# A change to a kernel

A Trainium2 kernel in raw Bass. Each change is traced through the code before it is run; then its result is given, and at the end why.

## The inputs

From the reference program:

~~~python
D_MODEL = 1024
BATCH = 1
SEQ = 256
DEPTH = 2
GRID_W = 64
CTX_LEN = 256
N_EVEN = (DEPTH + 1) // 2
N_ODD = DEPTH // 2
EPS = 1e-6
A_CH = D_MODEL // 2
CONV_K = 31
B_CH = D_MODEL // 2
B_HEADS = 8
B_HD = B_CH // B_HEADS
CHUNK = 128
IN_E = 2 * A_CH + 2 * B_CH
QK_NOPE = 128
QK_ROPE = 64
V_HD = 128
MLA_HEADS = D_MODEL // V_HD
Q_RANK = 384
KV_RANK = 256
IN_O = Q_RANK + KV_RANK + QK_ROPE
ROPE_AXIS = QK_ROPE // 2
ROPE_FREQS = ROPE_AXIS // 2
ROPE_BASE = 10000.0
Q_BLOCK = 128
ATTN_SCALE = (QK_NOPE + QK_ROPE) ** -0.5
D_FF = 2816
N_EXPERTS = 8
TOP_K = 2
D_EXPERT = 3584
DEPTH_2 = 1
HEAD_DIM = 64
ATTN_SCALE_2 = HEAD_DIM ** -0.5
SWA_HEADS = 8
SWA_KV_HEADS = 2
SWA_WINDOW = 128
SWA_Q = SWA_HEADS * HEAD_DIM
SWA_KV = SWA_KV_HEADS * HEAD_DIM
SSM_WIDTH = 512
SSM_GROUP = 16
SSM_GROUPS = SSM_WIDTH // SSM_GROUP
SSM_STATE = 64
DT_MIN = 0.001
DT_MAX = 0.1
MOBA_HEADS = 8
MOBA_KV_HEADS = 2
MOBA_BLOCK = 256
MOBA_TOPK = 3
MOBA_Q_CHUNK = 64
MOBA_Q = MOBA_HEADS * HEAD_DIM
def setup_inputs(seed=0):
    out = dict(first_inputs(seed))
    for name, value in second_inputs(seed + 1).items():
        if name != "x":
            out[name + "_2"] = value
    return out
def setup_inputs(seed=0):
    import zlib
    import numpy as np
    out = dict(_drawn_inputs(seed))
    spreads = {}
    factors = {'e_conv_b': 8.0,
     'e_ln_a_g': 7.093,
     'e_ln_a_b': 7.167,
     'e_ln_v_g': 8.0,
     'e_ln_v_b': 8.0,
     'e_b_s': 8.0,
     'o_g_q': 8.0,
     'o_g_kv': 8.0,
     'norm_mix_2': 5.911,
     'sinks_2': 77.425,
     'lam_re_2': 64.0,
     'lam_im_2': 37.52,
     'log_step_2': 39.384,
     'b_re_2': 52.28,
     'b_im_2': 53.024,
     'c_re_2': 52.872,
     'c_im_2': 51.68,
     'norm_ffn_2': 8.721,
     'norm_final_2': 22.541}
    for name, (base, spread) in spreads.items():
        noise = np.random.default_rng([zlib.crc32(name.encode()), seed]).standard_normal(out[name].shape)
        drawn = base * np.exp(spread * noise) if base else spread * noise
        out[name] = __import__('jax').numpy.asarray(drawn.astype(out[name].dtype))
    for name, factor in factors.items():
        out[name] = (out[name] * factor).astype(out[name].dtype)
    return out
~~~

## The kernel

This version passes the check below. Parts that the changes do not touch are left out, as marked.

~~~python
from contextlib import ExitStack
from dataclasses import dataclass
import numpy as np
import concourse.bass as bass
from concourse import mybir
F32 = mybir.dt.float32
F32R = mybir.dt.float32r
I32 = mybir.dt.int32
ALU = mybir.AluOpType
ACT = mybir.ActivationFunctionType
AX = mybir.AxisListType.X
P = 128
D = 1024
T = 256
KT = D // P
DEPTH = 2
EPS = 1e-6
CONV_K = 31
PAD = CONV_K // 2
# ... lines 20 to 23 left out
MLA_SCALE = (NOPE + ROPE) ** -0.5
# ... lines 25 to 48 left out
SLOT = 4096
N_ADA = 24
# ... lines 51 to 54 left out
UP_WIDE = 1024
# ... lines 56 to 76 left out
class Group:
# ... lines 78 to 88 left out
        out, at = [], 0
# ... lines 90 to 117 left out
    def cross(self, block, p):
        small = self.small_parts()
        return block * len(small) + small.index(p)
# ... lines 121 to 128 left out
def one(first, widths, up1, up3, turn, down, gathered=(0, 1), put_parts=None):
# ... lines 130 to 138 left out
def before(count, n=len(GROUPS)):
# ... lines 140 to 153 left out
ADA_FIRST = 4
ADA_PART = 4
COL_GROUPS = 4
Z_GROUPS = 16
def taps_after(m):
    first, last = (max(0, 2 * CONV_K * (n - 3) // (Z_GROUPS - 5)) for n in (m, m + 1))
    return range(first, last)
def ada_after(m):
    first, last = (ADA_FIRST + max(0, (N_ADA - ADA_FIRST) * (n - 2) // (Z_GROUPS - 2)) for n in (m, m + 1))
# ... lines 163 to 174 left out
B_SPLIT = 4
# ... lines 176 to 185 left out
QUARTER, SPLIT = SLOT // 4, 4
# ... lines 187 to 198 left out
F2_PAIRS = FF2 // 256
F2_FIRST = 2
FF2_TILED, SUM_BEHIND = 2, 4
REGION = 28288
def columns(sizes):
    at, out = 0, {}
# ... lines 205 to 216 left out
NORMS = [(KT, 2, True), (KT, 2, True), (KT, 2, True), (2, 2, False), (3, 1, False), (KT, 1, True),
         (KT, 2, False), (KT, 1, False), (KT, 1, False)]
# ... lines 219 to 224 stand in the diff
def by_set(n):
    return KT if n > N_MIX1 else 0
def h_before(n):
    return tiles_before(n) + by_set(n)
def scaled_before(n):
    return sum(kt for kt, _, mod in NORMS[:n] if mod) + by_set(n)
# ... lines 231 to 247 left out
def build(nc, A, out):
    with ExitStack() as ctx:
        def sb(name, *shape, dt=F32):
            return ctx.enter_context(nc.sbuf_tensor(name, list(shape), dt))
        def sem(name):
            return ctx.enter_context(nc.semaphore(name))
# ... lines 254 to 258 left out
        s_mixer_in = sem("mixer_in")
        s_ones_ready = sem("ones_ready")
# ... lines 261 to 267 stand in the diff
        s_ada_row = sem("ada_row")
        s_ada_cols = sem("ada_cols")
# ... lines 270 to 272 left out
        s_norm_std = sem("norm_std")
# ... lines 274 to 288 left out
        s_cat_hi = sem("cat_hi")
        s_out_hi = sem("out_hi")
# ... lines 291 to 297 stand in the diff
        s_v_std = sem("v_std")
        s_v_ln = sem("v_ln")
# ... lines 300 to 367 left out
        s_ht_ready = sem("ht_ready")
        s_he_ready = sem("he_ready")
# ... lines 370 to 376 stand in the diff
        s_ssm_f = sem("ssm_f")
        s_ssm_expanded = sem("ssm_expanded")
# ... lines 379 to 399 left out
        s_tile_ready = sem("tile_ready")
        s_n_lo_ready = sem("n_lo_ready")
# ... lines 402 to 408 stand in the diff
        s_diag_ready = sem("diag_ready")
        w_in = [s_w_in0, s_w_in1, s_w_in2]
        place_in = [s_place_in0, s_place_in1, s_place_in2, s_place_in3, s_place_in4, s_place_in5, s_place_in6,
                    s_place_in7, s_place_in8, s_place_in9, s_place_in10, s_place_in11, s_place_in12, s_place_in13]
        psum = ctx.enter_context(nc.psum_tensor("psum", [P, 8, 512], F32))
        def bank(b):
            return psum[:, b, :]
        def bank2(b):
            return psum[:, b, :].rearrange("p (s t) -> p s t", s=2)
        with nc.sbuf_tensor("ring", [P, RING, SLOT], F32) as ring:
            pass
        ring_r = sb("ring_r", P, RING, SLOT, dt=F32R)
        X = sb("X", P, 2, KT, T)
        with nc.sbuf_tensor("H", [P, 2, KT, T], F32) as H:
# ... lines 423 to 426 left out
        ones = sb("ones", P, P)
        mod = sb("mod", P, DEPTH, 48, 2)
        gain = sb("gain", P, 4, KT, 2)
        rstd = sb("rstd", P, 2, 512)
        warm = sb("warm", P, 1)
        gain12 = sb("gain12", P, KT)
        silu_c = sb("silu_c", P, KT, 32)
# ... lines 434 to 460 left out
        with nc.sbuf_tensor("region", [P, REGION], F32) as region:
            pass
        region_r = sb("region_r", P, REGION, dt=F32R)
        def reg(at, *shape):
            return placed(region, at, shape)
        def reg_r(at, *shape):
            return placed(region_r, at, shape)
        sq = reg(0, KT, 512)
        apad = reg(4096, 4, 2, T + 2 * PAD)
# ... lines 470 to 524 left out
        y_T = reg(10240, KT, T)
# ... lines 526 to 547 left out
        ssm_w = reg(12288, 2, 2, T)
        ssm_t = reg(13312, 2, 2, T)
# ... lines 550 to 559 stand in the diff
        qa_hi, qm_hi = reg_r(25600, 4, T), reg_r(26624, 4, T)
# ... lines 561 to 567 stand in the diff
                v = v.rearrange("p (a b) -> p a b", a=shape[0])
            return v
# ... lines 570 to 610 left out
        def cols(w, c, n, rows=None):
# ... lines 612 to 614 left out
        def _(sp):
# ... lines 616 to 680 left out
            def half(e, m, p, count):
                place = half_place(p)
                if m < UP_HALVES:
                    block, mat, ks = up_half(m)
                    w = A["o_exp_w3" if mat else "o_exp_w1"][0, e]
                    dst = place.rearrange("p (k n) -> p k n", k=len(ks))
                    src = cols(w, UP_WIDE * block, 2 * sub_block(block), (P * ks[0], P * ks[-1] + P))
                else:
                    at = 256 * (m - UP_HALVES)
                    dst = place
                    src = A["o_exp_w2"][0, e, at:at + 256, :].rearrange("(p two) n -> p (two n)", two=2)
# ... lines 692 to 722 left out
            def put_in2(n, dst, src):
                sp.dma_start(dst, src).then_inc(w_in[n % RING], 16)
# ... lines 725 to 742 left out
            for q in range(8):
                if q == 0:
                    sp.wait_ge(s_br_ready, 32)
                elif q < RING:
                    sp.wait_ge(s_tile_ready, 4 * q)
# ... lines 748 to 753 left out
            for k in range(0, KT, 2):
                sp.wait_ge(s_h_ready, h_before(N_END2) + k + 2)
                sp.dma_start(out[:, T * k:T * k + 2 * T], H[:, 0, k:k + 2, :].rearrange("p k t -> p (k t)")).then_inc(s_out_stored, 16)
            sp.wait_ge(s_out_stored, 64)
        @block.tensor
        def _(pe):
            def group(dst, pairs, arriving=False):
                for i, (lhsT, rhs) in enumerate(pairs):
                    if arriving:
                        pe.wait_ge(s_h_ready, h_before(N_MIX2) + KT + i + 1)
                    mm = pe.matmul(dst, lhsT, rhs, start=(i == 0), stop=(i == len(pairs) - 1))
                return mm
            def product(out, parts, start, stop):
                for n, (a_hi, a_lo, b_hi, b_lo) in enumerate(parts):
                    first, last = start and n == 0, stop and n == len(parts) - 1
                    pe.matmul(out, a_hi, b_hi, start=first, stop=False)
# ... lines 770 to 775 stand in the diff
                if n:
                    pe.wait_ge(s_norm_std, n)
                together, count = FOLDED.get(n, (1, 0))
                if count:
                    pe.wait_ge(s_folded, count)
                ks = [0] + list(range(together, kt))
# ... lines 782 to 787 stand in the diff
                for _ in range(products):
                    pe.matmul(bank(b), ones[:, :], const[:, 0:512], start=True, stop=True)
# ... lines 790 to 796 stand in the diff
                pe.wait_ge(w_in[c % RING], landed(c))
                if r == 0 and s >= len(ADA_BANKS):
                    pe.wait_ge(s_ada_row, s - len(ADA_BANKS) + 1)
                w, b = slot(c, 2), ADA_BANKS[s % len(ADA_BANKS)]
                for k in range(2):
                    for g in range(COL_GROUPS):
# ... lines 803 to 813 left out
            pe.wait_ge(s_norm_std, 1)
# ... lines 815 to 865 left out
            for q in range(8):
# ... lines 867 to 876 left out
                for i in range(4):
                    c = slice(i * P, (i + 1) * P)
                    for k in range(2):
                        at = 4 * half + 2 * kk + k
                        mm = product(bank(4 * n + i), [(w[:, k, c], v[:, k, c], cat_hi[:, at, :], cat_lo(at))],
                                     q in (0, 2) and k == 0, q in (5, 7) and k == 1)
                    if q in (5, 7):
                        mm.then_inc(s_residual_ready, 1)
                if q < 4:
# ... lines 886 to 892 stand in the diff
                    pe.wait_ge(s_ffn_free, 2 * c + i + 1)
                    for u in range(FU_PAIR):
                        pe.wait_ge(s_ffn_lo, 8 * c + FU_PAIR * i + u + 1)
                        if cs == 0 and i == 0:
                            pe.wait_ge(s_h_ready, h_before(N_FFN0) + 2 * u + 2)
# ... lines 898 to 922 left out
            for i in range(4):
                t = slice(P * i, P * i + P)
                for k in range(FT - DOWN_TILED, FT):
                    u = FU_UP + FU_DOWN + k
                    mm = product(bank(i), [(fw_hi[:, u % SPLIT, t], fw_lo[:, u % SPLIT, t],
# ... lines 928 to 934 stand in the diff
                        pe.wait_ge(s_h_ready, h_before(N_MIX1) + k + 1)
                    mm = pe.matmul(bank(3 + i)[:, 0:T], slot(CH_Q, KT, Q_RANK)[:, k, i * P:(i + 1) * P], H[:, 0, k, :],
# ... lines 937 to 943 left out
            for i in range(2):
                for k in range(KT):
                    if i == 0:
                        pe.wait_ge(s_h_ready, h_before(N_MIX1) + KT + k + 1)
# ... lines 948 to 960 left out
            for h in range(MLA_HEADS):
                if h == 2:
                    pe.wait_ge(s_lat_sb, 6)
                    pe.wait_ge(s_norm_std, N_Q + 1)
# ... lines 965 to 972 left out
            def token_values(i):
# ... lines 974 to 978 left out
                rows = slice((t % 2) * P, (t % 2 + 1) * P)
# ... lines 980 to 1020 left out
            for u in range(0, UNITS + 4, 2):
                if u < UNITS:
# ... lines 1023 to 1027 left out
                    for v in (u, u + 1):
                        h, q0 = mla_unit(v)
                        rows = slice(64 * (h % 2), 64 * (h % 2) + 64)
# ... lines 1031 to 1085 left out
            def gather(g, grp):
                pe.wait_ge(s_select_ready, g + 1)
                cap = grp.cap()
                per = grp.per_bank()
# ... lines 1090 to 1286 left out
            def scores(a):
                q, k, _, rows, g = head_parts(a)
# ... lines 1289 to 1299 left out
            def values(a):
                _, _, v, rows, g = head_parts(a)
# ... lines 1302 to 1370 left out
            for i in range(8):
# ... lines 1372 to 1375 left out
                group(bank(i)[:, 0:T], [(slot(n)[:, k, c:c + P], mixed[:, k, :]) for k in range(KT)]).then_inc(s_tile_ready, 1)
            def ff1(c, cs):
                for i in range(2):
                    b = 2 * ((2 * cs + i) % 3)
                    pe.wait_ge(s_ff1_free, 2 * c + i + 1)
                    for u in range(2):
                        pe.wait_ge(s_ff_lo, 4 * c + 2 * i + u + 1)
                        w = [v[:, 2 * i + u, :].rearrange("p (k n) -> p k n", k=4) for v in (f2_hi, f2_lo)]
                        for k in range(4):
                            if cs == 0 and i == 0:
# ... lines 1386 to 1394 stand in the diff
            for c in range(F2_FIRST):
                ff1(c, c)
# ... lines 1397 to 1399 left out
            pe.wait_ge(s_ff1_free, F2_PAIRS + 3)
            pe.wait_ge(s_norm_std, N_FFN2 + 1)
            def ff2(d, start, stop, ks=4):
                for k in range(ks):
# ... lines 1404 to 1411 stand in the diff
                ff2(d, False, False)
# ... lines 1413 to 1430 stand in the diff
        def down_unit(half, k):
            return slot(CH_DOWN + 3 * half + k // 8)[:, k % 8, :]
# ... lines 1433 to 1440 left out
        def _(act):
            def square(n, src, squares, ready, k):
                sets = NORMS[n][1]
# ... lines 1444 to 1446 left out
            def norm(n, src, squares, ready, dim, meanwhile=None, first=0):
                kt, sets, _ = NORMS[n]
                w = sets * T
                if n in FOLDED or n == N_END2:
                    act.activation(warm[:, :], ones[:, 0:1], ACT.Sqrt)
                for k in range(first, kt):
                    square(n, src, squares, ready, k)
# ... lines 1454 to 1459 stand in the diff
                kt, sets, _ = NORMS[n]
                layer, at = norm_place(n)
                for k in range(kt):
                    act.wait_ge(s_norm_scaled, scaled_before(n) + k + 1)
                    for s in range(sets):
                        a = act.activation(H[:, s, k, :], H[:, s, k, :], ACT.Identity, bias=mod[:, layer, at + k, s:s + 1])
# ... lines 1466 to 1468 left out
            def turned_over(k):
# ... lines 1470 to 1476 stand in the diff
            act.activation(mag, scr[:, 1, :], ACT.Exp).then_inc(s_ssm_sin, 1)
# ... lines 1478 to 1484 stand in the diff
                if s >= RING:
                    act.wait_ge(s_ada_cols, s - RING + 1)
                act.activation(ada_rows[:, s % RING, :], bank(ADA_BANKS[s % len(ADA_BANKS)]), ACT.Copy).then_inc(s_ada_row, 1)
            ada_row(0)
            def weights_hi(m):
# ... lines 1490 to 1494 left out
                act.activation(z_hi(m), z_unit(m), ACT.Copy).then_inc(s_weights_hi, 1)
            weights_hi(0)
            act.wait_ge(s_gain_ready, 1)
            for k in range(KT):
                for v in range(2):
                    a = act.activation(H_hi[:, v, k, :], H[:, v, k, :], ACT.Identity, bias=mod[:, 0, k, v:v + 1],
# ... lines 1501 to 1507 stand in the diff
                    act.wait_ge(s_z_ready, m + 1)
# ... lines 1509 to 1521 left out
                if m == Z_GROUPS - 2:
                    act.wait_ge(s_v_var, 1)
                    act.activation(v_rs, v_mv[:, :, 1], ACT.Sqrt, bias=EPS).then_inc(s_v_std, 1)
                    act.wait_ge(s_lna_sum, 1)
                    act.activation(rstd[:, 1, :], bank(LNA_BANK), ACT.Copy, scale=1.0 / 512).then_inc(s_lna_mean, 1)
            def out_weights_hi(q):
# ... lines 1528 to 1531 left out
                act.activation(out_hi[:, q % 4, :, :], out_unit(q), ACT.Copy).then_inc(s_out_hi, 1)
# ... lines 1533 to 1537 left out
            for i in range(4):
                act.wait_ge(s_bo_ready, i + 1)
                act.activation(cat_hi[:, 4 + i, :], u_out[:, i, :], ACT.Copy).then_inc(s_values_hi, 1)
            act.wait_ge(s_lna_sum, 2)
            act.activation(rstd[:, 0, :], bank(LNA_BANK), ACT.Sqrt, bias=EPS, scale=1.0 / 512).then_inc(s_lna_std, 1)
            for i in range(4):
                act.wait_ge(s_lna_scaled, i + 1)
                act.activation(conv_out[:, i, :], conv_out[:, i, :], ACT.Silu, bias=pr("ln_a_b")[:, i:i + 1],
                               scale=pr("ln_a_g")[:, i:i + 1])
            act.drain()
            for i in range(4):
                act.activation(cat_hi[:, i, :], conv_out[:, i, :], ACT.Copy).then_inc(s_cat_hi, 1)
# ... lines 1550 to 1630 left out
            for u in range(UNITS + 3):
                if u < UNITS:
# ... lines 1633 to 1635 left out
                    act.activation(probs[:, u % 3, :], bank(S_BANKS[u % 4]), ACT.Exp, bias=neg_max[:, u % 4:u % 4 + 1],
                                   scale=MLA_SCALE, accum_out=row_sum[:, u % 4:u % 4 + 1]).then_inc(s_exp_ready, 1)
# ... lines 1638 to 1655 left out
            for i in range(4):
                act.wait_ge(s_htok_t, i + 1)
                act.activation(h_tok[:, i // 2, 512 * (i % 2):512 * (i % 2) + 512], bank(HTOK_BANK + i), ACT.Identity,
                               scale=rtok[:, i // 2:i // 2 + 1]).then_inc(s_htok_sb, 1)
            act.wait_ge(s_gap_ready, 1)
            act.activation(g2, gap, ACT.Exp).then_inc(s_gap_exp, 1)
            def tokens(g, grp):
                act.wait_ge(s_gather_ready, g + 1)
                cap, per = grp.cap(), grp.per_bank()
# ... lines 1665 to 1735 left out
            def take(t):
                _, kind, _, (name, i) = PROJ[t]
                act.wait_ge(s_proj_ready, t + 1)
                src = bank(proj_bank(t))[:, 0:T]
# ... lines 1740 to 1744 left out
            def soft(a):
                act.wait_ge(s_am_ready, a + 1)
                for i, (lo, hi) in enumerate(((0, P), (P, 384))):
                    x = act.activation(p2[:, a % 2, lo:hi], p2[:, a % 2, lo:hi], ACT.Exp, bias=a_neg[:, a % 2, i:i + 1],
                                       scale=SCALE2, accum_out=a_sum[:, a % 2, i:i + 1])
# ... lines 1750 to 1757 left out
            def unit_high(u):
# ... lines 1759 to 1763 left out
                last = u - B_SPLIT
# ... lines 1765 to 1778 left out
            for r in range(ROUNDS + 1):
# ... lines 1780 to 1802 left out
                if r:
                    take_turned(2 * r - 1)
                    act.wait_ge(s_ao_ready, 2 * r)
                    dst = qa if r <= 4 else qm
                    act.activation(dst[:, (r - 1) % 4, :], bank(3)[:, 0:T], ACT.Copy).then_inc(s_ao_sb, 1)
# ... lines 1808 to 1812 left out
            for u in range(EARLY_UNITS + 2, BRANCH_UNITS):
# ... lines 1814 to 1820 left out
                if 8 <= u < 12:
                    act.wait_ge(s_br_free, 8 + 2 * (u - 8) + 2)
                    act.activation(glu_hi[:, u - 8, :], glu_z[:, u - 8, :], ACT.Copy).then_inc(s_values_hi, 1)
# ... lines 1824 to 1826 left out
            act.wait_ge(s_tile_ready, 1)
            for k in range(KT):
                square(N_FFN2, X, sq2, updated(X_MOE), k)
                act.activation(n_hi[:, k, :], X[:, 0, k, :], ACT.Identity, scale=pr("norm_ffn")[:, k:k + 1]).then_inc(s_tile_hi, 1)
                if k == 0:
# ... lines 1832 to 1854 stand in the diff
            for first, work in ((C2_FF1, ff1), (C2_FF2, ff2)):
                for c in range(F2_FIRST):
                    n = first + c
                    act.wait_ge(w_in[n % RING], landed2(n))
                    work(c, c)
                with act.Fori(0, 2) as i:
                    for q in range(3):
                        n = first + F2_FIRST + q
                        act.wait_ge(w_in[n % RING], 16 * i + landed2(n))
                        work(3 * i + F2_FIRST + q, F2_FIRST + q)
# ... lines 1865 to 1880 stand in the diff
                if behind:
                    behind(kt - 1)
            def fold_squares(n, squares, k, order=range(KT)):
                dve.wait_ge(s_norm_sq, tiles_before(n) + k + 1)
                w = NORMS[n][1] * T
# ... lines 1886 to 1901 left out
            def modulation(layer, first, last, gains, turned):
# ... lines 1903 to 1905 left out
                dve.tensor_tensor(mod[:, layer, first:last, :],
                                  psum[:, 7, at + 2 * first:at + 2 * last].rearrange("p (v s) -> p v s", s=2),
                                  b.unsqueeze(2).broadcast_to([P, last - first, 2]), ALU.add).then_inc(s_mod_ready, 1)
                dve.drain()
                for w in gains:
                    i = 2 * layer + w
                    g = pr("norm_g")[:, 8 * i:8 * i + 8]
# ... lines 1913 to 1919 stand in the diff
            for t, place in enumerate(SLOT_PLACE):
# ... lines 1921 to 1965 left out
            dve.wait_ge(s_norm_std, 1)
# ... lines 1967 to 1984 left out
            def conv_tap(step):
                pair, k = divmod(step, CONV_K)
                for i in (2 * pair, 2 * pair + 1):
                    if k == 0:
                        x = dve.tensor_scalar(conv[i], apad[:, i, :, 0:T], taps[:, i, 0:1], pr("conv_b")[:, i:i + 1], ALU.mult, ALU.add)
                    else:
                        x = dve.scalar_tensor_tensor(conv[i], apad[:, i, :, k:k + T], taps[:, i, k:k + 1], conv[i], ALU.mult, ALU.add)
                    if k == CONV_K - 1:
# ... lines 1993 to 1999 stand in the diff
                    dve.wait_ge(s_sig_ready, i + 1)
# ... lines 2001 to 2028 left out
            for i in range(4):
                dve.tensor_tensor(conv_out[:, i, :], conv_out[:, i, :], rstd[:, 1, :], ALU.subtract).then_inc(s_lna_centered, 1)
# ... lines 2031 to 2052 left out
            for i in range(4):
                dve.tensor_tensor(conv_out[:, i, :], conv_out[:, i, :], rstd[:, 0, :], ALU.mult).then_inc(s_lna_scaled, 1)
# ... lines 2055 to 2065 left out
            def ffn_lo(c, cs, u):
                dve.wait_ge(s_ffn_hi, 8 * c + u + 1)
                hi, lo = (v[:, u % SPLIT, :].rearrange("p (k w n) -> p k w n", k=2, w=2) for v in (fw_hi, fw_lo))
                dve.tensor_tensor(lo, up_unit(cs, u), hi.bitcast(F32), ALU.subtract).then_inc(s_ffn_lo, 1)
# ... lines 2070 to 2080 left out
            def ffn_product(p, ps):
                dve.wait_ge(s_ffn_silu, p + 1)
                dve.tensor_tensor(ffn_h[:, bass.ds(p, 1), :].rearrange("p a t -> p (a t)"), ffn_s[:, ps % 3, :],
                                  bank(2 * (ps % 3) + 1), ALU.mult).then_inc(s_ffn_free, 1)
# ... lines 2085 to 2094 left out
            for half in range(2):
                for k in range(FT):
# ... lines 2097 to 2104 left out
                        add_gated(k - 5, s_ffn_used, half_used(0), k - 1, 0, 40, 2)
                    if half and 11 <= k < 14:
# ... lines 2107 to 2119 stand in the diff
                k, half = divmod(i, 2)
                dve.tensor_tensor(ukv_part(i, ring_r), ukv_part(i, ring), ukv_hi[k][:, 1024 * half:1024 * half + 1024].bitcast(F32),
# ... lines 2122 to 2137 left out
            for i in range(2):
                dve.wait_ge(s_rot_ready, i + 2)
                pair = slice(2 * i, 2 * i + 2)
# ... lines 2141 to 2143 left out
                dve.tensor_tensor(q_r[:, pair, :], q_r[:, pair, :], rot_t[:, pair, :], ALU.add).then_inc(s_qr_ready, 1)
# ... lines 2145 to 2319 left out
            def experts(g, grp, ev, cr, hv, previous, following, following_first):
                parts = grp.parts()
                for at, (j, m) in enumerate(grp.order()):
# ... lines 2323 to 2326 left out
                    for block in range(UP_BLOCKS):
                        width = sub_block(block)
                        for q in range(len(parts)):
                            done = grp.up_done(parts[q][0], block, 0)
                            if at == done + 1 and parts[q][1] == 32:
                                dve.wait_ge(s_half_used, hv + done + 1)
                                s = grp.cross(block, q)
                                if s:
                                    last = (block, grp.small_parts()[-2]) if q == grp.small_parts()[-1] and len(grp.small_parts()) > 1 else (
                                        block - 1, grp.small_parts()[-1])
                                    dve.wait_ge(s_up_silu, ev + grp.event(*last) + 1)
                                both_rows(0, grp.up1[q], width).then_inc(s_up_cross, 1)
                    for block in range(UP_BLOCKS):
                        width = sub_block(block)
                        for q in range(len(parts)):
                            done = grp.up_done(parts[q][0], block, 1)
                            if at == done + 1:
                                dve.wait_ge(s_half_used, hv + done + 1)
                                if parts[q][1] == 64:
                                    rows, other = slice(0, P), bank(grp.up3[q])[:, 0:width]
                                else:
                                    both_rows(1, grp.up3[q], width)
                                    dve.drain()
                                    rows, other = slice(0, 64), cross_sum[0:64, 1, 0:width]
                                dve.wait_ge(s_up_silu, ev + grp.event(block, q) + 1)
                                dve.tensor_tensor(e_h[rows, q, 0:width], e_h[rows, q, 0:width], other, ALU.mult).then_inc(s_eh_ready, 1)
# ... lines 2353 to 2359 stand in the diff
                        GROUPS[g - 1] if g else None, following, following.first)
            dve.wait_ge(s_items_ready, 2)
            n_loop = dve.value_load(item_list[0:1, N_ITEMS:N_ITEMS + 1], min_val=1, max_val=1 + SPARE)
            with dve.Fori(0, n_loop) as i:
                experts(i + len(GROUPS), LAST, i * events_of(LAST) + before(events_of), i * crosses_of(LAST) + before(crosses_of),
                        i * HALVES + STATIC_HALVES, GROUPS[-1], LAST, i + LAST.first + 1)
# ... lines 2366 to 2373 left out
            for i, tile in enumerate(TAIL):
# ... lines 2375 to 2378 left out
                dve.tensor_scalar(x12[:, tile, :], X[:, 0, tile, :], gain12[:, tile:tile + 1], None, ALU.mult).then_inc(s_h_ready, 1)
# ... lines 2380 to 2389 left out
            for k in range(KT):
                dve.tensor_tensor(H[:, 0, k, :], x12[:, k, :], r12, ALU.mult).then_inc(s_h_ready, 1)
# ... lines 2392 to 2396 left out
            dve.wait_ge(s_norm_std, N_MIX2 + 1)
# ... lines 2398 to 2500 left out
            def add_branch(g, gate0):
# ... lines 2502 to 2505 left out
                dve.tensor_tensor(mixed[:, i, :], mixed[:, i, :], mix_t[:, i % 2, :], ALU.add).then_inc(s_br_free, 1)
# ... lines 2507 to 2510 left out
            for u in range(BRANCH_UNITS):
# ... lines 2512 to 2519 left out
                if b == 0:
                    for g in (2 * u, 2 * u + 1):
                        dve.wait_ge(s_br_ready, g + 1)
                        dve.tensor_tensor(mixed[:, g, :], bank(branch_bank(g))[:, 0:T], gates[:, g, :], ALU.mult).then_inc(s_br_free, 1)
# ... lines 2524 to 2530 left out
            def add_bank(i, ready, count):
                dve.wait_ge(ready, count)
                dve.tensor_tensor(X[:, 0, i, :], X[:, 0, i, :], bank(i)[:, 0:T], ALU.add).then_inc(s_x_updated, 1)
            def ff1_lo(c, cs, u):
                dve.wait_ge(s_ff_hi, 4 * c + u + 1)
                hi, lo = (v[:, u, :].rearrange("p (k n) -> p k n", k=4) for v in (f2_hi, f2_lo))
                dve.tensor_tensor(lo, ff1_unit(cs, u), hi.bitcast(F32), ALU.subtract).then_inc(s_ff_lo, 1)
# ... lines 2538 to 2550 left out
            r2 = rstd[:, N_FFN2 % 2, 0:T]
            dve.wait_ge(s_norm_sum, N_FFN2 + 1)
            dve.tensor_scalar(r2, bank(7)[:, 0:T], 1.0 / D, EPS, ALU.mult, ALU.add)
# ... lines 2554 to 2565 stand in the diff
                        ff1_lo(c, cs, u)
                    if u % 2 and (u > 1 or cs > 0):
                        squared(2 * c + u // 2 - 1, 2 * cs + u // 2 - 1)
            def ff2(d, ds):
                for k in range(4):
# ... lines 2571 to 2575 left out
                    dve.tensor_tensor(f2_lo[:, k, :], ff2_unit(ds, k), f2_hi[:, k, :].bitcast(F32), ALU.subtract).then_inc(s_ff_lo, 1)
            for work in (ff1, ff2):
                for c in range(F2_FIRST):
                    work(c, c)
                with dve.Fori(0, 2) as i:
# ... lines 2581 to 2594 stand in the diff
            n = 1
            while n < SSM_L:
# ... lines 2597 to 2631 left out
            for half in range(2):
                rows = slice(64 * half, 64 * half + 64)
# ... lines 2634 to 2641 left out
            pool.wait_ge(s_norm_std, N_FFN2 + 1)
            for p in range(F2_PAIRS):
                pool.wait_ge(s_ff1_free, p + 4)
# ... lines 2645 to 2703 left out
def kernel(**inputs):
# ... lines 2705 to 2710 left out
    for name, value in given.items():
        a = np.ascontiguousarray(value)
        arrays[f"in_{name}"] = a
        A[name] = nc.dram_tensor(f"in_{name}", a.shape, mybir.dt.from_np(a.dtype), kind="ExternalInput").ap()
# ... lines 2715 to 2718 left out
~~~

## The check

Each version is built for the chip and then run in the instruction-level simulator with its race detector on. The run must end, and the outputs must be finite and agree with the reference within bounds. A version can fail by a data race, a semaphore race, a deadlock, NaN or inf, wrong values, a read of memory that it has not written, or a refusal by the build. The simulator fills memory that was never written with NaN and refuses most reads of bytes that still belong to an earlier tile. The race detector takes semaphore waits and drains, with what follows from them, as order. Queue order serves between TensorE's matmuls and transposes, except in the row-tile case below; on another engine it does not order a compute instruction's write after an earlier compute instruction's read, whatever the distance. It also counts as data races, when nothing orders them, two engines on one PSUM bank and 32-partition quadrant, reads included; two matmuls from different row tiles of one tiling mode into one bank and quadrant; and two Pool instructions in which different Q7 cores both read or both write the same 16 partitions, the cores being counted from each operand's start partition. A wait on an engine's compute instruction covers its earlier compute instructions. Most reads of SBUF or PSUM bytes last written under another tensor's name are refused, padding included.

## Change 1, to the kernel above

~~~diff
--- before.py
+++ after.py
@@ -219,6 +219,8 @@
 (N_MIX0, N_FFN0, N_MIX1, N_KV, N_Q, N_MOE, N_MIX2, N_FFN2, N_END2) = range(9)
 NORM_BANK = {N_FFN0: 0, N_END2: 0}
 FOLDED = {N_FFN0: (4, 1), N_MIX1: (4, 2), N_MOE: (KT - 1, 3), N_MIX2: (KT, 4), N_FFN2: (KT - 1, 5)}
+SPREAD = (N_FFN0, N_MIX1, N_END2)
+BACK_BANK = 4
 LOGIT_BANK, SUM_BANK, SHIFT_BANK, HTOK_BANK = 0, 2, 3, 4
 def tiles_before(n):
     return sum(kt for kt, _, _ in NORMS[:n])
@@ -261,7 +263,6 @@
         s_gate_u_in = sem("gate_u_in")
         s_val_in = sem("val_in")
         s_v_in = sem("v_in")
-        s_silu_zero = sem("silu_zero")
         s_silu_c = sem("silu_c")
         s_gain_ready = sem("gain_ready")
         s_ada_used = sem("ada_used")
@@ -291,7 +292,6 @@
         s_out_lo = sem("out_lo")
         s_out_used = sem("out_used")
         s_sig_ready = sem("sig_ready")
-        s_pad_zero = sem("pad_zero")
         s_a_ready = sem("a_ready")
         s_v_act = sem("v_act")
         s_v_var = sem("v_var")
@@ -370,7 +370,9 @@
         s_ye_sb = sem("ye_sb")
         s_y_ready = sem("y_ready")
         s_y_added = sem("y_added")
-        s_y_zero = sem("y_zero")
+        s_zeroed = sem("zeroed")
+        s_factor_ready = sem("factor_ready")
+        s_factor_back = sem("factor_back")
         s_ssm_theta = sem("ssm_theta")
         s_ssm_theta2 = sem("ssm_theta2")
         s_ssm_sin = sem("ssm_sin")
@@ -402,7 +404,7 @@
         s_ff_hi = sem("ff_hi")
         s_ff_lo = sem("ff_lo")
         s_ff_used = sem("ff_used")
-        s_ff1_relu = sem("ff1_relu")
+        s_ff1_cross = sem("ff1_cross")
         s_ff_scaled = sem("ff_scaled")
         s_ff1_free = sem("ff1_free")
         s_out_stored = sem("out_stored")
@@ -550,10 +552,11 @@
         ssm_h = reg(14336, 2, 4, T)
         diag_d = reg(16384, 4, P)
         sq2, sq_end = reg(9728, KT, T), reg(0, KT, T)
-        n_hi, n_lo = reg_r(11776, KT, T), reg_r(25600, KT, T)
-        d_hi, d_lo = reg_r(9728, SPLIT, T), reg_r(10752, SPLIT, T)
-        f2_hi, f2_lo = reg_r(16384, SPLIT, QUARTER), reg_r(20480, SPLIT, QUARTER)
-        mixed = reg(14336, KT, T)
+        n_pair, d_pair = reg_r(24192, KT, 2 * T), reg_r(9728, SPLIT, 2 * T)
+        n_hi, n_lo = n_pair[:, :, 0:T], n_pair[:, :, T:2 * T]
+        d_hi, d_lo = d_pair[:, :, 0:T], d_pair[:, :, T:2 * T]
+        f2_hi, f2_lo = reg_r(11776, SPLIT, QUARTER), reg_r(20096, SPLIT, QUARTER)
+        mixed = reg(17408, KT, T)
         glu_s, glu_z = reg(19456, 2, T), reg(19968, 4, T)
         mix_t = reg(10752, 2, T)
         unit_hi = [reg_r(21504 + 1024 * i, 1024) for i in range(B_SPLIT)]
@@ -561,7 +564,7 @@
         u_hi, glu_hi = reg_r(12288, 4, T), reg_r(13312, 4, T)
         qa_lo, qm_lo, u_lo, glu_lo = reg_r(6144, 4, T), reg_r(7936, 4, T), reg_r(9728, 4, T), reg_r(19968, 4, T)
         branch_values = [(qa, qa_hi, qa_lo), (u_T, u_hi, u_lo), (qm, qm_hi, qm_lo), (glu_z, glu_hi, glu_lo)]
-        ff_h, ff_relu = reg(0, 32, T), reg(8192, 6, T)
+        ff_h, ff_sum = reg(0, 32, T), reg(8192, 6, T)
         def sm(at, *shape):
             v = small[:, at:at + int(np.prod(shape))]
             if len(shape) == 2:
@@ -770,6 +773,22 @@
                     pe.matmul(out, a_hi, b_lo, start=False, stop=False)
                     mm = pe.matmul(out, a_lo, b_hi, start=False, stop=last)
                 return mm
+            def product2(b, a_hi, a_lo, pair, start, stop):
+                pe.matmul(bank(b), a_hi, pair, start=start, stop=False)
+                return pe.matmul(bank(b)[:, T:2 * T], a_lo, pair[:, 0:T], start=False, stop=stop)
+            def spread_sum(n, tile, first, last):
+                w = NORMS[n][1] * T // COL_GROUPS
+                for g in range(COL_GROUPS):
+                    mm = pe.matmul(psum[32 * g:32 * g + 32, NORM_BANK.get(n, 7), 0:w], ones[:, 0:32], tile[:, w * g:w * g + w],
+                                   start=first, stop=last)
+                return mm
+            def factor_back(n):
+                w = NORMS[n][1] * T // COL_GROUPS
+                pe.wait_ge(s_factor_ready, SPREAD.index(n) + 1)
+                for g in range(COL_GROUPS):
+                    rows = slice(32 * g, 32 * g + 32)
+                    mm = pe.matmul(psum[:, BACK_BANK + g, 0:w], ones[rows, :], rstd[rows, n % 2, 0:w], start=True, stop=True)
+                mm.then_inc(s_factor_back, 1)
             def norm(n, squares, order=None):
                 kt, sets, _ = NORMS[n]
                 w = sets * T
@@ -782,6 +801,9 @@
                 for k in ks:
                     pe.wait_ge(s_norm_sq, tiles_before(n) + k + 1)
                     tile = order[k] if order else k
+                    if n in SPREAD:
+                        mm = spread_sum(n, squares[:, tile, 0:w], k == 0, k == ks[-1])
+                        continue
                     mm = pe.matmul(bank(NORM_BANK.get(n, 7))[:, 0:w], ones[:, :], squares[:, tile, 0:w], start=(k == 0), stop=(k == ks[-1]))
                 mm.then_inc(s_norm_sum, 1)
             def stay_busy(products, b):
@@ -790,7 +812,7 @@
             def h_tiles(n):
                 pe.wait_ge(s_h_ready, h_before(n) + NORMS[n][0])
             pe.wait_ge(s_small_in, 64)
-            pe.wait_ge(s_ones_ready, 1)
+            pe.wait_ge(s_ones_ready, 2)
             norm(N_MIX0, sq)
             def ada(c):
                 s, r = divmod(c, ADA_PART)
@@ -886,7 +908,9 @@
                     mm.then_inc(s_out_used, 1)
             norm(N_FFN0, sq_ffn)
             pe.sem_inc(s_ffn_used, SPLIT)
-            stay_busy(9, 6)
+            stay_busy(1, 3)
+            factor_back(N_FFN0)
+            stay_busy(3, 3)
             def ffn_up(c, cs):
                 for i in range(2):
                     b = 2 * ((2 * cs + i) % 3)
@@ -928,7 +952,9 @@
                                             g_hi[:, u % SPLIT, :], g_lo[:, u % SPLIT, :])], False, k == FT - 1)
                 mm.then_inc(s_residual_ready, 1)
             norm(N_MIX1, sq_ffn)
-            stay_busy(3, 6)
+            stay_busy(1, 2)
+            factor_back(N_MIX1)
+            stay_busy(1, 2)
             def q_latent(i, arriving=False):
                 for k in range(KT):
                     if arriving:
@@ -1386,9 +1412,8 @@
                                 pe.wait_ge(s_n_lo_ready, 4 * u + k + 1)
                             for m in range(2):
                                 t = slice(P * m, P * m + P)
-                                mm = product(bank(b + m)[:, 0:T], [(w[0][:, k, t], w[1][:, k, t], n_hi[:, 4 * u + k, :],
-                                                                    n_lo[:, 4 * u + k, :])],
-                                             u == 0 and k == 0, u == 1 and k == 3)
+                                mm = product2(b + m, w[0][:, k, t], w[1][:, k, t], n_pair[:, 4 * u + k, :],
+                                              u == 0 and k == 0, u == 1 and k == 3)
                         mm.then_inc(s_ff_used, SPLIT + 1 if cs == 0 and i == 0 and u == 0 else 1)
                     if cs == 0 and i == 0:
                         norm(N_FFN2, sq2)
@@ -1404,8 +1429,7 @@
                     pe.wait_ge(s_ff_lo, F2_UP + 4 * d + k + 1)
                     for i in range(8):
                         t = slice(P * i, P * i + P)
-                        mm = product(bank(i)[:, 0:T], [(f2_hi[:, k, t], f2_lo[:, k, t], d_hi[:, k, :], d_lo[:, k, :])],
-                                     start and k == 0, stop and k == 3)
+                        mm = product2(i, f2_hi[:, k, t], f2_lo[:, k, t], d_pair[:, k, :], start and k == 0, stop and k == 3)
                     mm.then_inc(s_ff_used, 1)
             ff2(0, True, False)
             with pe.Fori(1, F2_CHUNKS - 1) as d:
@@ -1413,18 +1437,20 @@
             ff2(F2_CHUNKS - 1, False, False, 4 - FF2_TILED)
             def sum_of_tile(k):
                 pe.wait_ge(s_norm_sq, tiles_before(N_END2) + k + 1)
-                return pe.matmul(bank(NORM_BANK[N_END2])[:, 0:T], ones[:, :], sq_end[:, k, 0:T], start=(k == 0), stop=(k == KT - 1))
+                return spread_sum(N_END2, sq_end[:, k, 0:T], k == 0, k == KT - 1)
             pe.wait_ge(s_ff_lo, 2 * F2_UP)
             pe.wait_ge(s_norm_std, N_END2)
             for i in range(KT):
                 t = slice(P * i, P * i + P)
-                product(bank(i)[:, 0:T], [(f2_hi[:, k, t], f2_lo[:, k, t], d_hi[:, k, :], d_lo[:, k, :])
-                                          for k in range(4 - FF2_TILED, 4)], False, True).then_inc(s_tile_ready, 1)
+                for k in range(4 - FF2_TILED, 4):
+                    mm = product2(i, f2_hi[:, k, t], f2_lo[:, k, t], d_pair[:, k, :], False, k == 3)
+                mm.then_inc(s_tile_ready, 1)
                 if i >= SUM_BEHIND:
                     sum_of_tile(i - SUM_BEHIND)
             for k in range(KT - SUM_BEHIND, KT):
                 mm = sum_of_tile(k)
             mm.then_inc(s_norm_sum, 1)
+            factor_back(N_END2)
         def up_unit(c, u):
             k, at = 2 * (u % 4), P * (u // 4)
             return slot(CH_UP + c)[:, k:k + 2, :].rearrange("p k (w n) -> p k w n", w=2)[:, :, :, at:at + P]
@@ -1454,6 +1480,11 @@
                 if meanwhile:
                     meanwhile()
                 act.wait_ge(s_norm_sum, n + 1)
+                if n in SPREAD:
+                    w //= COL_GROUPS
+                    act.activation(rstd[:, n % 2, 0:w], bank(NORM_BANK.get(n, 7))[:, 0:w], ACT.Sqrt, bias=1024 * EPS, scale=1024.0 / dim
+                                   ).then_inc(s_norm_std, 1)
+                    return
                 act.activation(rstd[:, n % 2, 0:w], bank(NORM_BANK.get(n, 7))[:, 0:w], ACT.Sqrt, bias=EPS, scale=1.0 / dim
                                ).then_inc(s_norm_std, 1)
             def shift(n):
@@ -1470,7 +1501,7 @@
                 if k == 0:
                     act.drain()
             act.wait_ge(s_small_in, 64)
-            act.wait_ge(s_silu_zero, 1)
+            act.wait_ge(s_ones_ready, 1)
             act.activation(silu_c[:, :, 0:2], pr("c").rearrange("p (k s) -> p k s", k=KT), ACT.Silu).then_inc(s_silu_c, 1)
             act.activation(scr[:, 0, :], pr("log_step"), ACT.Exp).then_inc(s_ssm_theta, 1)
             act.wait_ge(s_ssm_theta2, 1)
@@ -1478,7 +1509,7 @@
             act.wait_ge(s_ssm_theta2, 2)
             act.activation(sin1, scr[:, 2, :], ACT.Sin)
             act.activation(scr[:, 3, :], scr[:, 2, :], ACT.Sin, scale=0.5).then_inc(s_ssm_sin, 1)
-            act.wait_ge(s_ones_ready, 1)
+            act.wait_ge(s_ones_ready, 2)
             norm(N_MIX0, X, sq, lambda k: act.wait_ge(s_x_in, 16), D)
             def ada_row(s):
                 act.wait_ge(s_ada_used, ADA_PART * (s + 1))
@@ -1501,7 +1532,7 @@
                                        scale=gain[:, 0, k, v:v + 1])
                 a.then_inc(s_tile_hi, 1)
             weights_hi(1)
-            act.wait_ge(s_pad_zero, 1)
+            act.wait_ge(s_zeroed, 1)
             for m in range(Z_GROUPS):
                 i, part = z_group(m)
                 if part == 0:
@@ -1832,23 +1863,22 @@
                     act.wait_ge(w_in[C2_FF1 % RING], landed2(C2_FF1))
                 if k < SPLIT:
                     ff1_split(0, k)
-            def relu(p, ps):
+            def cross(p, ps):
                 act.wait_ge(s_ff_used, 2 * (p + 1) + SPLIT)
-                for m in range(2):
-                    a = act.activation(ff_relu[:, 2 * (ps % 3) + m, :], bank(2 * (ps % 3) + m)[:, 0:T], ACT.Relu)
-                a.then_inc(s_ff1_relu, 1)
+                b = 2 * (ps % 3)
+                act.activation(ff_sum[:, b:b + 2, :], psum[:, b:b + 2, T:2 * T], ACT.Copy).then_inc(s_ff1_cross, 1)
             def ff1(c, cs):
                 for u in range(4):
                     if cs:
                         act.wait_ge(s_ff_used, 4 * c + u + 1)
                         ff1_split(cs, u)
                     if u % 2 and (u > 1 or cs > 0):
-                        relu(2 * c + u // 2 - 1, 2 * cs + u // 2 - 1)
+                        cross(2 * c + u // 2 - 1, 2 * cs + u // 2 - 1)
             def ff2(d, ds):
                 for k in range(4):
                     act.wait_ge(s_ff_used, F2_UP + 4 * d + k + 1)
                     if ds == 0 and k == 1:
-                        relu(F2_PAIRS - 1, F2_PAIRS - 1)
+                        cross(F2_PAIRS - 1, F2_PAIRS - 1)
                     act.wait_ge(s_ff_scaled, 2 * d + k // 2 + 1)
                     act.activation(d_hi[:, k, :], ff_h[:, bass.ds(4 * d + k, 1), :].rearrange("p a t -> p (a t)"), ACT.Copy)
                     act.activation(f2_hi[:, k, :], ff2_unit(ds, k), ACT.Copy).then_inc(s_ff_hi, 1)
@@ -1865,16 +1895,31 @@
             norm(N_END2, X, sq_end, updated(X_MIX2), D)
         @block.vector
         def _(dve):
+            def factor(n):
+                w = NORMS[n][1] * T
+                r = rstd[:, n % 2, 0:w // COL_GROUPS]
+                dve.wait_ge(s_norm_std, n + 1)
+                dve.reciprocal(r, r).then_inc(s_factor_ready, 1)
+                dve.wait_ge(s_factor_back, SPREAD.index(n) + 1)
+                per = COL_GROUPS // NORMS[n][1]
+                return [psum[:, BACK_BANK + per * s:BACK_BANK + per * s + per, 0:w // COL_GROUPS] for s in range(NORMS[n][1])]
+            def scaled(n, dst, src, g, r):
+                if n in SPREAD:
+                    dst, src = (v.rearrange("p (g t) -> p g t", g=COL_GROUPS // NORMS[n][1]) for v in (dst, src))
+                return dve.scalar_tensor_tensor(dst, src, g, r, ALU.mult, ALU.mult)
             def norm(n, src, dst, g, signal, behind=None):
                 kt, sets, _ = NORMS[n]
-                dve.wait_ge(s_norm_std, n + 1)
-                r = rstd[:, n % 2, 0:sets * T]
-                dve.reciprocal(r, r)
-                dve.drain()
+                if n in SPREAD:
+                    r = factor(n)
+                else:
+                    dve.wait_ge(s_norm_std, n + 1)
+                    r = rstd[:, n % 2, 0:sets * T]
+                    dve.reciprocal(r, r)
+                    dve.drain()
+                    r = [r[:, s * T:(s + 1) * T] for s in range(sets)]
                 for k in range(kt):
                     for s in range(sets):
-                        i = dve.scalar_tensor_tensor(dst[:, s, k, :], src[:, s, k, :], g(k, s), r[:, s * T:(s + 1) * T],
-                                                     ALU.mult, ALU.mult)
+                        i = scaled(n, dst[:, s, k, :], src[:, s, k, :], g(k, s), r[s])
                     i.then_inc(signal, 1)
                     if behind and k:
                         behind(k - 1)
@@ -1913,7 +1958,7 @@
                     dve.scalar_tensor_tensor(gain[:, i, :, :], mod[:, layer, 24 * w + 8:24 * w + 16, :], 1.0,
                                              g.unsqueeze(2).broadcast_to([P, KT, 2]), ALU.add, ALU.mult)
                 dve.drain()
-            dve.memset(silu_c[:, :, :], 0.0).then_inc(s_silu_zero, 1)
+            dve.memset(silu_c[:, :, :], 0.0).then_inc(s_ones_ready, 1)
             dve.memset(ones[:, :], 1.0).then_inc(s_ones_ready, 1)
             dve.sem_inc(s_ffn_free, 3)
             dve.sem_inc(s_ff1_free, 3)
@@ -1993,7 +2038,7 @@
                         x.then_inc(s_conv_ready, 1)
                 dve.drain()
             weights_lo(1)
-            dve.wait_ge(s_pad_zero, 1)
+            dve.wait_ge(s_zeroed, 1)
             for m in range(Z_GROUPS - 2):
                 if m < 8 and m % 2:
                     i = m // 2
@@ -2107,13 +2152,10 @@
                         fold_squares(N_MIX1, sq_ffn, k - 10)
             for i in range(4, KT):
                 add_gated(i, s_residual_ready, KT + i - 3, i - 4, 0, 40, 2)
-            dve.wait_ge(s_norm_std, N_MIX1 + 1)
+            r = factor(N_MIX1)
             for s in range(2):
-                r = rstd[:, N_MIX1 % 2, s * T:(s + 1) * T]
-                dve.reciprocal(r, r)
-                dve.drain()
                 for k in range(KT):
-                    dve.scalar_tensor_tensor(H[:, s, k, :], X[:, s, k, :], gain[:, 2, k, s:s + 1], r, ALU.mult, ALU.mult
+                    scaled(N_MIX1, H[:, s, k, :], X[:, s, k, :], gain[:, 2, k, s:s + 1], r[s]
                                              ).then_inc(s_norm_scaled, 1)
             for i in range(UKV_UNITS):
                 dve.wait_ge(s_weights_hi, Z_GROUPS + i + 1)
@@ -2353,7 +2395,7 @@
                     if at == SELECT_AT:
                         dve.wait_ge(s_put_turned, g + 1)
                         select(following, following_first)
-            dve.wait_ge(s_y_zero, 1)
+            dve.wait_ge(s_zeroed, 2)
             for g, grp in enumerate(GROUPS):
                 following = (GROUPS + (LAST,))[g + 1]
                 experts(g, grp, before(events_of, g), before(crosses_of, g), before(halves_of, g),
@@ -2554,12 +2596,12 @@
             dve.drain()
             dve.reciprocal(r2, r2).then_inc(s_norm_std, 1)
             def squared(p, ps):
-                dve.wait_ge(s_ff1_relu, p + 1)
-                for m in range(2):
-                    b = 2 * (ps % 3) + m
-                    x = dve.tensor_tensor(ff_h[:, bass.ds(2 * p + m, 1), :].rearrange("p a t -> p (a t)"), ff_relu[:, b, :],
-                                          bank(b)[:, 0:T], ALU.mult)
-                x.then_inc(s_ff1_free, 1)
+                dve.wait_ge(s_ff1_cross, p + 1)
+                b = 2 * (ps % 3)
+                both = ff_sum[:, b:b + 2, :]
+                dve.tensor_tensor(both, both, psum[:, b:b + 2, 0:T], ALU.add)
+                dve.drain()
+                dve.scalar_tensor_tensor(ff_h[:, bass.ds(2 * p, 2), :], both, 0.0, both, ALU.max, ALU.mult).then_inc(s_ff1_free, 1)
             def ff1(c, cs):
                 for u in range(4):
                     if cs:
@@ -2581,14 +2623,17 @@
                     for q in range(3):
                         work(3 * i + F2_FIRST + q, F2_FIRST + q)
             for i in range(KT):
+                dve.wait_ge(s_tile_ready, KT + i + 1)
+                dve.tensor_tensor(X[:, 0, i, :], X[:, 0, i, :], bank(i)[:, T:2 * T], ALU.add)
+                dve.drain()
                 add_bank(i, s_tile_ready, KT + i + 1)
             norm(N_END2, X, H, column("norm_final"), s_h_ready)
         @block.gpsimd
         def _(pool):
-            pool.memset(apad, 0.0).then_inc(s_pad_zero, 1)
+            pool.memset(apad, 0.0).then_inc(s_zeroed, 1)
             pool.wait_ge(s_ssm_f, 1)
             pool.wait_ge(s_x_updated, X_MIX1)
-            pool.memset(y_T, 0.0).then_inc(s_y_zero, 1)
+            pool.memset(y_T, 0.0).then_inc(s_zeroed, 1)
             pool.wait_ge(s_half_used, STATIC_HALVES - PLACES + TABLE_PLACES)
             pool.tensor_copy(rot_re[:, :, 0], cos1)
             pool.tensor_copy(rot_im[:, :, 0], sin1)
~~~

### Trace

**Step 1. Hunks in order.**
- Constants: `SPREAD`, `BACK_BANK = 4`.
- Semaphores: `s_silu_zero`, `s_pad_zero`, `s_y_zero`, `s_ff1_relu` go. `s_zeroed`, `s_factor_ready`, `s_factor_back`, `s_ff1_cross` come, so the total is level.
- Region: `n_pair`, `d_pair`, `f2_hi`, `f2_lo` and `mixed` move; `ff_relu` becomes `ff_sum`.
- PE helpers: `product2`, `spread_sum`, `factor_back`; `norm` branches on `SPREAD`.
- PE waits `s_ones_ready` 2. `stay_busy` moves to bank 3 (FFN0) and bank 2 (MIX1), each around a `factor_back`.
- ff1, ff2 and the tail use `product2`; the tail ends with `factor_back(N_END2)`.
- ACT: narrow Sqrt with factor 1024; waits renamed; `relu` becomes `cross`.
- DVE: `factor`, `scaled`, a changed `squared`, and a two-part add at the end.
- Pool: both memsets raise `s_zeroed`.

**Step 2. Merged semaphores.** DVE issues the `silu_c` memset, then the `ones` memset, each raising `s_ones_ready`. Value 1 therefore means `silu_c`, and 2 means both. ACT waits 1 before the Silu and 2 before `norm(N_MIX0)`; PE waits 2. One engine produces both increments in order. On Pool, `apad` gives 1; `y_T` gives 2 only after waits on `s_ssm_f` and `s_x_updated`. The experts wait 2. Each old wait has its counterpart.

**Step 3. Spread sum arithmetic.** FFN0 and MIX1 have two sets: w = 512/4 = 128. Group g writes partitions 32g..32g+31, columns 0:128, from tile columns 128g..128g+127. Is `start` on four matmuls in one bank harmful? The Trainium skill's PSUM page says `first_mm` clears bank × quadrants written, so each group clears only its own. All four span K=128, thus one row tile and four column tiles, which may share a bank. ACT reads all 128 partitions, all written. Sqrt(1024·sum/dim + 1024·EPS) = 32·std; the reciprocal is 1/(32·std). `factor_back` sums 32 identical rows with ones and gives 1/std on 128 partitions. END2 has w = 64, and its 256 tokens fall into four blocks. The scaling is exact.

**Step 4. factor_back operands.** `ones[rows,:]` and `rstd[rows, n % 2, 0:w]` both start at partition 32g, K=32, and the outputs go to banks 4, 5, 6, 7. Do different row tiles meet in one bank? No, `BACK_BANK + g` differs for each. `bias=1024 * EPS` is a float like the former `bias=EPS`. Whether the builder needs such a constant registered is not shown; the skill allows immediates.

**Step 5. FFN0 banks.** Were banks 4..7 free? DVE adds every residual bank to X before `factor`, and `s_factor_ready` follows those adds in its stream. Bank 3 for `stay_busy(1, 3)`: PE has waited for all of the norm's squares, hence all X tiles, so it has been read. `stay_busy(3, 3)` runs while DVE reads 4..7, in another bank. `ffn_up` c=0 uses banks 0..3; its i=0 waits `s_h_ready` up to 2u+2 = 8 for u=3, so every factor read is complete before cs=1 writes banks 4 and 5. Bank 0, the sum, was read by ACT before `s_norm_std` and the factor wait.

**Step 6. MIX1 banks.** The sum sits in bank 7, which g=3 overwrites only after ACT then DVE have finished. DVE reads banks 4,5 for set 0 and 6,7 for set 1. PE's `q_latent` writes `bank(3 + i)`. With `arriving`, i=0 (bank 3) waits to `h_before(N_MIX1)+8`, all of set 0. Then i=1,2 write banks 4,5, whose last readers are set 0's. Is a bank of 6,7 written while set 1 is being scaled? The banks of the next two products are in lines left out, so this stays unclosed. `stay_busy(1, 2)` avoids the banks being read.

**Step 7. Counts and cycles.** SPREAD indices give waits 1, 2, 3. PE has no wait between `norm` and `factor_back` for FFN0 or MIX1. DVE raises ready before waiting for back. No cycle appears. `rstd` rows: FFN0 uses 1, MIX1 uses 0, END2 uses 0. The later ACT rewrite for N_Q follows a PE sum issued after `factor_back`. The DVE call for FFN0 is left out.

**Step 8. scaled shapes.** For two sets, `[P,256]` becomes `[P,2,128]`, matching two banks × 128. For one set, `[P,4,64]` matches four banks × 64. Only `r` is in PSUM, so the limit of one PSUM tensor input holds.

**Step 9. Region layout.** d_pair is 9728..11776, f2_hi 11776..15872, mixed 17408..19456, f2_lo 20096..24192, n_pair 24192..28288 = REGION. These are disjoint. sq2 is 9728..11776 and touches only d_pair, as before. n_hi[0] lands in unit_hi's bytes and later ones in qa_hi and qm_hi: ACT writes after `s_tile_ready` 1, a PE instruction issued after all branch products, which closes those reads. f2_hi covers u_hi, glu_hi and part of ssm_h, all consumed by then. f2_lo covers glu_z and glu_lo and follows ACT through `s_ff_hi`. PE still reads `mixed` for tiles 1..7 at that time, and nothing new lands on 17408..19456. Is 17408..19456 idle when DVE writes `mixed` during the early branch units? Printed names there: none; diag_d ends at 16896 and glu_s begins at 19456. Lines 470-547 are left out.

**Step 10. product2.** hi×[hi|lo] fills 512 columns, one bank; lo×hi adds to columns T:2T. With `start` on the first matmul, all bits are cleared, then set over 512 columns, so the second accumulates. The sum of halves equals the old three products. Columns 0:T never see `stop`, which the skill says has no observable effect on hardware.

**Step 11. cross and squared.** Pair 0: PE banks 0,1; ACT waits `s_ff_used` 6, copies T:2T to ff_sum 0,1; DVE waits cross 1, adds 0:T, drains, then max(x,0)·x, and frees. Pair 3 reuses banks 0,1: PE waits `s_ff1_free` 4 = 3 + pair 0. ACT's rewrite of ff_sum[0:2] follows PE's pair 3. Last pair 15: slot 15%3 = 0, equal to PE's static `(2 * cs + i) % 3` = 9%3. ACT and DVE reads of one bank are separated by `s_ff1_cross`.

**Step 12. Tail.** For i=0, PE runs k=2,3 and raises tile_ready. DVE adds T:2T, drains, adds 0:T, then raises `s_x_updated`. `sum_of_tile(0)` at i=4 waits for square 0, after bank 0 was read. At i=7 it sums tile 3. `factor_back` overwrites 4..7 only after DVE's adds of all eight.

**Step 13. Weighing.** No printed line yields a fault. The riskiest new access is PE writing banks 4,5 in `q_latent` against DVE's factor reads, closed by the arriving wait and DVE's set-major order. Residual doubt lies in the unseen users of 17408..19456, the unseen latent banks and the constant bias. The forecast is a pass.

Verdict before the run: it passes the check (chance of passing: 77 in 100).

### Result

The version passed the check. It also gave the right result on a Trainium2 chip.

## Why change 1 passed

A near version failed with a data race:

~~~text
PsumBankConflict: PSUM bank conflict (core 0): PE WRITE(psum) and the earlier PE WRITE(psum) both use PSUM bank 7, partitions 0-31, and nothing orders them: the earlier instruction is PE instruction #869 and engine PE is only synchronized with PE instructions through #867. PSUM collision: two Tensor Engine matmuls from different row tiles (stationary operands at SBUF partitions 0 and 32, tiling mode 32x128) write the same PSUM bank quadrant (partitions 0-127 and 0-127) without ordering. The PE array runs different row tiles of one tiling mode concurrently; on trn2 this is NRT error 1004 (PSUM_COLLISION) at 4 or more fp32 columns per matmul and silently wrong sums at 1-2 columns.
[cut]
~~~

From that version to this one (the hunks that bear on the fault; 2 others are left out):

~~~diff
--- before.py
+++ after.py
@@ -221,5 +221,5 @@
 FOLDED = {N_FFN0: (4, 1), N_MIX1: (4, 2), N_MOE: (KT - 1, 3), N_MIX2: (KT, 4), N_FFN2: (KT - 1, 5)}
 SPREAD = (N_FFN0, N_MIX1, N_END2)
-BACK_BANK = {N_FFN0: 7, N_MIX1: 7, N_END2: 0}
+BACK_BANK = 4
 LOGIT_BANK, SUM_BANK, SHIFT_BANK, HTOK_BANK = 0, 2, 3, 4
 def tiles_before(n):
@@ -788,5 +788,5 @@
                 for g in range(COL_GROUPS):
                     rows = slice(32 * g, 32 * g + 32)
-                    mm = pe.matmul(psum[:, BACK_BANK[n], w * g:w * g + w], ones[rows, :], rstd[rows, n % 2, 0:w], start=True, stop=True)
+                    mm = pe.matmul(psum[:, BACK_BANK + g, 0:w], ones[rows, :], rstd[rows, n % 2, 0:w], start=True, stop=True)
                 mm.then_inc(s_factor_back, 1)
             def norm(n, squares, order=None):
@@ -909,7 +909,7 @@
             norm(N_FFN0, sq_ffn)
             pe.sem_inc(s_ffn_used, SPLIT)
-            stay_busy(1, 6)
+            stay_busy(1, 3)
             factor_back(N_FFN0)
-            stay_busy(3, 6)
+            stay_busy(3, 3)
             def ffn_up(c, cs):
                 for i in range(2):
@@ -953,7 +953,7 @@
                 mm.then_inc(s_residual_ready, 1)
             norm(N_MIX1, sq_ffn)
-            stay_busy(1, 6)
+            stay_busy(1, 2)
             factor_back(N_MIX1)
-            stay_busy(1, 6)
+            stay_busy(1, 2)
             def q_latent(i, arriving=False):
                 for k in range(KT):
@@ -1902,5 +1902,10 @@
                 dve.reciprocal(r, r).then_inc(s_factor_ready, 1)
                 dve.wait_ge(s_factor_back, SPREAD.index(n) + 1)
-                return bank(BACK_BANK[n])[:, 0:w]
+                per = COL_GROUPS // NORMS[n][1]
+                return [psum[:, BACK_BANK + per * s:BACK_BANK + per * s + per, 0:w // COL_GROUPS] for s in range(NORMS[n][1])]
+            def scaled(n, dst, src, g, r):
+                if n in SPREAD:
+                    dst, src = (v.rearrange("p (g t) -> p g t", g=COL_GROUPS // NORMS[n][1]) for v in (dst, src))
+                return dve.scalar_tensor_tensor(dst, src, g, r, ALU.mult, ALU.mult)
             def norm(n, src, dst, g, signal, behind=None):
                 kt, sets, _ = NORMS[n]
~~~

The place where this could most easily break is `factor_back`. Its four matmuls take `ones[rows, :]` and `rstd[rows, n % 2, 0:w]` with `rows = slice(32 * g, 32 * g + 32)`, so they run in four different row tiles, and each writes all 128 partitions. Queue order does not cover matmuls of different row tiles of one tiling mode in one bank and quadrant. The rule is in the PSUM skill page and in the message.

The line that keeps it right is `psum[:, BACK_BANK + g, 0:w]`: g = 0..3 gives banks 4, 5, 6, 7, one per row tile. The near version wrote `psum[:, BACK_BANK[n], w * g:w * g + w]`, with disjoint columns but one bank, 7 for N_FFN0 and N_MIX1. The message names bank 7 and stationary operands at partitions 0 and 32, which are g = 0 and g = 1; which of the two norms was hit is not printed.

The reader follows the move: `factor` returns a view of `per` banks for each set, and `scaled` splits source and destination into matching blocks. `spread_sum` may keep one bank, because K = 128 makes one row tile and its four outputs are separate column tiles in separate quadrants. `stay_busy` moves to banks 3 and 2, outside 4 to 7.

The trace in hindsight. The forecast was right. Step 4 decided it: it asked whether different row tiles meet in one bank and closed that with `BACK_BANK + g`, the very line that differs from the near version. Step 13 instead ranked `q_latent` on banks 4 and 5 as riskiest.

Step 7 is false in "No cycle appears. `rstd` rows: FFN0 uses 1, MIX1 uses 0, END2 uses 0" only if the indices disagree; N_FFN0 = 1, N_MIX1 = 2 and N_END2 = 8 give 1, 0, 0, so it stands. Step 9 is false in one detail: of the later `n_hi` tiles, 1 (24704..24960) and 2 (25216..25472) also land in `unit_hi`, which ends at 25600, and tile 7 (27776..28032) lies past `qm_hi`, which ends at 27648. This does not touch the forecast. 

Step 6 (banks of the later latent products), step 9 (users of 17408..19456) and the FFN0 call in step 7 rested on left-out lines. The result settles those doubts and the constant bias of step 4.

To carry over. When a change adds matmuls of one tiling mode whose operands start at different 32-partition rows, check that no two of them write one PSUM bank and quadrant unordered; disjoint columns do not help, while K = 128 matmuls to separate column tiles may share a bank.
